# A change to a kernel

A Trainium2 kernel in raw Bass. Each change is traced through the code before it is run; then its result is given, and at the end why.

## The inputs

From the reference program:

~~~python
D_MODEL = 1024
BATCH = 1
SEQ = 512
DEPTH = 2
N_MIXERS = 2
N_POOL_GROUPS = 4
POOL_GROUP = D_MODEL // N_POOL_GROUPS
POOL_WINDOWS = (2, 4, 8, 16)
N_HEADS = 16
QK_NOPE = 64
QK_ROPE = 32
V_HEAD = 64
Q_LORA = D_MODEL // 4
KV_LORA = D_MODEL // 8
ROPE_THETA = 10000.0
D_FF = 11 * D_MODEL // 4
Q_BLOCK = 128
EPS = 1e-6
N_MOD = 9
N_POOL_LAYERS = (DEPTH + 1) // 2
N_MLA_LAYERS = DEPTH // 2
ATTN_SCALE = (QK_NOPE + QK_ROPE) ** -0.5
HEAD_DIM = 64
SB_HEADS = 8
SB_WIDTH = SB_HEADS * HEAD_DIM
NSA_HEADS = 8
NSA_KV_HEADS = 2
NSA_GROUP = NSA_HEADS // NSA_KV_HEADS
NSA_WIDTH = NSA_HEADS * HEAD_DIM
NSA_KV_WIDTH = NSA_KV_HEADS * HEAD_DIM
NSA_BRANCHES = 3
CMP_LEN = 32
CMP_STRIDE = 16
CMP_HIDDEN = 256
SEL_BLOCK = 64
SEL_TOP_N = 8
WINDOW = 512
NORM_EPS = 1e-6
FORCED_BONUS = 1e4
NEG_INF = -1e30
N_IN = 4 * SB_WIDTH + NSA_WIDTH + 6 * NSA_KV_WIDTH + NSA_BRANCHES * NSA_HEADS + NSA_WIDTH + 2 * D_MODEL
_drawn_inputs = setup_inputs
def setup_inputs(seed=0):
    out = dict(first_inputs(seed))
    for name, value in second_inputs(seed + 1).items():
        if name != "x":
            out[name + "_2"] = value
    return out
def setup_inputs(seed=0):
    import zlib
    import numpy as np
    out = dict(_drawn_inputs(seed))
    spreads = {}
    factors = {'pool_b': 3.956,
     'mla_q_norm': 6.183,
     'norm_g_2': 8.0,
     'q_norm_g_2': 8.0,
     'k_norm_g_2': 8.0,
     'cmp_pe_2': 8.0,
     'cmp_b1_2': 8.0}
    for name, (base, spread) in spreads.items():
        noise = np.random.default_rng([zlib.crc32(name.encode()), seed]).standard_normal(out[name].shape)
        drawn = base * np.exp(spread * noise) if base else spread * noise
        out[name] = __import__('jax').numpy.asarray(drawn.astype(out[name].dtype))
    for name, factor in factors.items():
        out[name] = (out[name] * factor).astype(out[name].dtype)
    return out
~~~

## The kernel

This version passes the check below. Parts that the changes do not touch are left out, as marked.

~~~python
from contextlib import ExitStack
import numpy as np
import concourse.bass as bass
from concourse import mybir
ALU = mybir.AluOpType
ACT = mybir.ActivationFunctionType
AXX = mybir.AxisListType.X
F32 = mybir.dt.float32
F32R = mybir.dt.float32r
I32 = mybir.dt.int32
P = 128
D = 1024
S = 512
# ... lines 14 to 17 left out
RAW, RING, LEAD = 2, 4, 2
# ... lines 19 to 22 left out
ATTN_SCALE = 96 ** -0.5
# ... lines 24 to 30 left out
        self.sem, self.values, self.planned, self.given = sem, {}, 0, 0
# ... lines 32 to 39 left out
    def at(self, label):
        return self.values[label]
    def give(self, instruction, label):
        self.given += 1
        assert self.values[label] == self.given, (label, self.values[label], self.given)
        instruction.then_inc(self.sem, 1)
# ... lines 46 to 50 left out
        self.tile, self.sem, self.count, self.free = tile, sem, 0, None
# ... lines 52 to 54 left out
class Chain:
    def __init__(self, engine, sem):
        self.engine, self.sem, self.n = engine, sem, 0
    def link(self, instruction):
        instruction.then_inc(self.sem, 1)
        self.n += 1
    def sync(self):
        self.engine.wait_ge(self.sem, self.n)
    def step(self, instruction):
        self.link(instruction)
        self.sync()
class Columns:
    def __init__(self):
        self.at, self.n = {}, 0
    def add(self, name, n):
        self.at[name] = self.n
# ... lines 71 to 81 left out
def kernel_program(nc, stream, ada, xT, params, consts, constsr, pool_band, mla_rope, rope_cst,
                   pos, w2, held, out, NU):
    col = param_columns()
    with ExitStack() as ctx:
        top = [(nc.sbuf_base + 63) // 64 * 64]
        def at(name, shape, dt=F32):
            size = 4 * int(np.prod(shape[1:]))
            made = nc.alloc_sbuf_tensor_at(name, shape, dt, offset=top[0])
            top[0] += (size + 31) // 32 * 32
            return made
# ... lines 92 to 101 left out
        std = at("std", [P, S])
        rstd_base = top[0]
        rstd = at("rstd", [P, S])
        ta_base = top[0]
        ta = at("ta", [P, 2, S])
        tb = at("tb", [P, 2, S])
# ... lines 108 to 148 left out
        square_tiles = [sq[:, 0], sq[:, 1], std[:], rstd[:], ta[:, 0], ta[:, 1], tb[:, 0], tb[:, 1]]
# ... lines 150 to 182 left out
        psum = ctx.enter_context(nc.psum_tensor("psum", [P, 8, S], F32))
        def sem(name):
            return ctx.enter_context(nc.semaphore(name))
# ... lines 186 to 196 left out
        hi_ready, lo_ready, lo_begun = sem("hi_ready"), sem("lo_ready"), sem("lo_begun")
# ... lines 198 to 201 left out
        prod = Signal(sem("products"))
        evac = Signal(sem("evacuated"))
        evac_hi = Signal(sem("evacuated_hi"))
        sq_ready = Signal(sem("squares"))
        sums = Signal(sem("sums"))
# ... lines 207 to 216 left out
        scaled = Signal(sem("scaled"))
        part_hi = Signal(sem("part_hi"))
        h_ready = Signal(sem("h_ready"))
        value = Signal(sem("values"))
        full = Signal(sem("h_in_full"))
        combined = Signal(sem("combined"))
        combined_hi = Signal(sem("combined_hi"))
        combined_lo = Signal(sem("combined_lo"))
        summed = Signal(sem("weights_summed"))
        added = sem("weights_added")
# ... lines 227 to 233 stand in the diff
        def bank(g):
            return psum[:, g % 4]
        class Cursor:
            u, g, d, r, added = 0, 4, 0, 0, 0
        cur = Cursor()
        source, home, negated = {}, {}, set()
        def plan_loads(first, end):
            for u in range(first, end):
                slot = raw_slots[cur.r % RAW]
                home[u] = (slot, slot.free, cur.d)
                source[u] = (slot.tile, slot.sem, slot.plan())
                slot.free = (lo_ready, u + 1)
# ... lines 246 to 261 left out
        FFNS = ("ffn0", "ffn1", "ffn2", "ffn3")
        def plan_pre(L):
            if L in FULL:
                if L == "ffn0":
                    sq_ready.plan(*[(L, "pre", c) for c in range(NC)])
                    x_squares.plan((L, "pre"))
                    sums.plan((L, "pre", NC - 1))
                else:
                    for c in (NC - 2, NC - 1):
                        x_squares.plan((L, "pre", c))
                        sums.plan((L, "pre", c))
# ... lines 273 to 278 left out
        def plan_post(L):
# ... lines 280 to 284 left out
            sums.plan((F, "y"), (F, "xy"), (F, "z"))
# ... lines 286 to 291 left out
        def plan_ffn(L):
# ... lines 293 to 306 left out
            if L == "ffn0":
                plan_loads(u, u + 2)
                for v, slot in ((u + 2, pair_slots[2]), (u + 3, pair_slots[0])):
                    home[v] = (slot, None, cur.d)
                    source[v] = (slot.tile, slot.sem, slot.plan())
                    slot.free = (lo_ready, v + 1)
# ... lines 313 to 317 left out
            for j in range(PAIRS):
# ... lines 319 to 330 left out
                plan_pair_load(L, j, "a21", z, d + 2, None, (lo_ready, u + 5))
                plan_pair_load(L, j, "a22", b, d + 3, None, (lo_ready, u + 6))
                plan_pair_load(L, j, "last", w, d + 3, u + 6, (lo_ready, u + 7))
# ... lines 334 to 372 left out
        def split_hi(act, u):
            if u >= own["units"]:
                return
            tile, ready, count = source[u]
            act.wait_ge(ready, count)
            if u >= RING:
                act.wait_ge(prod.sem, prod.at(("u", u - RING)))
            act.activation(w_hi[:, u % RING], tile, ACT.Copy,
                           scale=-1.0 if u in negated else 1.0).then_inc(hi_ready, 1)
        def split_lo(dve, u, early=False):
            if not early and (own["by_gpsimd"] <= u < own["ffn3", "u"] + LEAD or u >= own["by_gpsimd_2"] - LEAD):
                return
            if u == own["ffn3", "u"] + LEAD:
                dve.wait_ge(lo_ready, u)
            dve.wait_ge(hi_ready, u + 1)
            low = w_hi[:, u % RING].bitcast(F32)
            if u in negated:
                op = dve.scalar_tensor_tensor(out=w_lo[:, u % RING], in0=source[u][0], scalar=-1.0, in1=low,
                                              op0=ALU.mult, op1=ALU.subtract)
            else:
                op = dve.tensor_tensor(w_lo[:, u % RING], source[u][0], low, ALU.subtract)
            op.then_inc(lo_ready, 1)
        def low_gpsimd(pool, u):
            pool.wait_ge(hi_ready, u + 1)
            pool.tensor_tensor(w_lo[:, u % RING], source[u][0], w_hi[:, u % RING].bitcast(F32),
                               ALU.subtract).then_inc(lo_ready, 1)
        def lows_gpsimd(pool, first, end):
            pool.wait_ge(lo_ready, first)
            for u in range(first, end):
                low_gpsimd(pool, u)
# ... lines 403 to 407 left out
        def three_passes(pe, dst, weights, moving, first=True, last=True, skip=False):
# ... lines 409 to 423 left out
        def dense_first(pe, L, u, g, units, lag=0):
            first = range(units if lag == 0 else 3)
            pe.wait_ge(part_hi.sem, part_hi.at((L, 0)))
            for m in first:
                pe.wait_ge(lo_ready, u + m + 1)
# ... lines 429 to 435 left out
            for k in range(1, NC + lag):
                if k < NC:
                    pe.wait_ge(h_ready.sem, h_ready.at((L, k)))
                for m in range(units):
# ... lines 440 to 442 left out
                    if c == 0:
                        pe.wait_ge(lo_ready, u + m + 1)
# ... lines 445 to 449 left out
        def dense(pe, u, g):
            pe.wait_ge(lo_ready, u + 1)
# ... lines 452 to 462 left out
        def column_sums(pe, squares, b, place, first=False):
# ... lines 464 to 479 left out
        def first_squares_act(act):
            for c in range(NC):
                if c % 2 == 0:
                    act.wait_ge(x_loaded[c // 2], 16)
                sq_ready.give(act.activation(square_tiles[c], X[:, c], ACT.Square, scale=1.0 / 32), ("ffn0", "pre", c))
# ... lines 485 to 488 left out
            act.activation(silu_row[:, 0:S], psum[:, 0], ACT.Copy)
            act.activation(silu_row[:, S:D], psum[:, 1], ACT.Copy).then_inc(row_ready, 1)
            full_root_act(act, "ffn0")
        def first_squares_dve(dve, order):
            total = square_tiles[0]
            dve.wait_ge(sq_ready.sem, sq_ready.at(("ffn0", "pre", 0)))
            for c in range(1, NC):
                dve.wait_ge(sq_ready.sem, sq_ready.at(("ffn0", "pre", c)))
                op = dve.tensor_tensor(total, total, square_tiles[c], ALU.add)
                if c < NC - 1:
                    order.step(op)
                else:
                    x_squares.give(op, ("ffn0", "pre"))
        def full_root_act(act, L):
            act.wait_ge(sums.sem, sums.at((L, "pre", NC - 1)))
            roots.give(act.activation(stat[:, 3], sum_columns(4, 0), ACT.Sqrt, bias=eps[:, 0:1]), (L, "pre"))
        def full_pe(pe, L):
            pe.wait_ge(x_squares.sem, x_squares.at((L, "pre")))
            sums.give(column_sums(pe, square_tiles[0], 4, 0, first=True), (L, "pre", NC - 1))
        def gathered_pe(pe, L):
            for part, c in enumerate((NC - 2, NC - 1)):
                pe.wait_ge(x_squares.sem, x_squares.at((L, "pre", c)))
                sums.give(column_sums(pe, sq[:, part], 4, 0, first=(part == 0)), (L, "pre", c))
        def gather_dve(dve, order, L, c):
# ... lines 513 to 515 left out
            if c == 0:
                order.link(square(sq[:, 0]))
            elif c < NC - 1:
                order.step(square(sq[:, 1]))
                added = dve.tensor_tensor(sq[:, 0], sq[:, 0], sq[:, 1], ALU.add)
                if c < NC - 2:
                    order.step(added)
# ... lines 523 to 534 left out
        def pre_act(act, L, shift=None, between=None):
            for c in range(NC):
                act.wait_ge(scaled.sem, scaled.at((L, c)))
                if shift is None:
                    op = act.activation(h_hi[:, c], tb[:, c % 2], ACT.Copy)
                else:
                    op = act.activation(h_hi[:, c], tb[:, c % 2], ACT.Identity, bias=mod[:, shift, c:c + 1])
                part_hi.give(op, (L, c))
                if L in FFNS:
                    full.give(act.activation(h_full[:, c], tb[:, c % 2], ACT.Identity, bias=mod[:, shift, c:c + 1]),
# ... lines 545 to 551 left out
        def negate_act(act, L, c):
            act.wait_ge(full.sem, full.at((L, c)))
            act.activation(t_sum[:, T3, c // 2], h_full[:, c, HALF:S], ACT.Copy, scale=-1.0).then_inc(parts_negated, 1)
        def scale_dve(dve, L, c, columns):
# ... lines 556 to 559 left out
            scaled.give(dve.scalar_tensor_tensor(out=tb[:, c % 2], in0=X[:, c], scalar=columns[:, c:c + 1],
                                                 in1=psum[:, 5], op0=ALU.mult, op1=ALU.mult), (L, c))
        def low_dve(dve, L, c, shift):
            dve.wait_ge(part_hi.sem, part_hi.at((L, c)))
            if shift is None:
                op = dve.tensor_tensor(h_lo[:, c], tb[:, c % 2], h_hi[:, c].bitcast(F32), ALU.subtract)
            else:
                op = dve.scalar_tensor_tensor(out=h_lo[:, c], in0=tb[:, c % 2], scalar=mod[:, shift, c:c + 1],
                                              in1=h_hi[:, c].bitcast(F32), op0=ALU.add, op1=ALU.subtract)
            h_ready.give(op, (L, c))
        def column_dve(dve, own_order, to, gains, index, weight=1.0):
            dve.wait_ge(mod_biased, index - 1)
            own_order.step(dve.scalar_tensor_tensor(out=to[:], in0=mod[:, index], scalar=1.0, in1=gains,
                                                    op0=ALU.add, op1=ALU.mult))
            if weight != 1.0:
                own_order.step(dve.tensor_scalar(to[:], to[:], weight, None, ALU.mult))
        def pre_dve(dve, L, columns, shift=None):
# ... lines 577 to 582 left out
        def post_chunk_act(act, L, n, g, y, scale=1.0 / 32, bias=0.0):
            F = (L, "post")
            units_ahead = n == NC - 1 and ahead(L) is not None
            if units_ahead:
                split_hi(act, ahead(L))
# ... lines 588 to 596 left out
            to_y, to_z = ((std[:], tb[:, 0]) if n == 0 else (ta[:, 0], ta[:, 1]) if n == NC - 1
                          else (tile[:, 0], tile[:, 1]))
            act.activation(to_y, bank(g + n), ACT.Square, scale=scale, bias=bias).then_inc(sq_ready.sem, 1)
            if units_ahead:
                split_hi(act, ahead(L) + 1)
            act.activation(to_z, y(n), ACT.Square, scale=1.0 / 32).then_inc(sq_ready.sem, 1)
            if n == NC - 1:
                sq_ready.give_loop(F, 2 * NC)
        def post_chunk_dve(dve, own_order, L, n, g, y):
# ... lines 606 to 608 left out
            if units_ahead and L != "mla":
                split_lo(dve, ahead(L), early=True)
# ... lines 611 to 673 left out
        def post_act(act, L):
            F = (L, "post")
            act.wait_ge(sums.sem, sums.at((F, "y")))
# ... lines 677 to 679 left out
        def post_dve(dve, own_order, L, y, after, columns, shift):
# ... lines 681 to 684 left out
            dve.wait_ge(sums.sem, sums.at((F, "z")))
# ... lines 686 to 848 left out
        def pair_pe(pe, L, j):
            u = own[L, j]
            of_a, of_b, of_c = pair_banks(j)
            def product(r, b, moving, first):
                pe.wait_ge(lo_ready, u + r + 1)
# ... lines 854 to 884 left out
        def first_chunks_pe(pe, L, u0, g0):
            late = {2: (0, 1), 3: (2,), 4: (3,), 5: (4,), 6: (5,), 7: (6, 7)}
            def chunk(m, c):
                if c == 0:
                    pe.wait_ge(lo_ready, u0 + m + 1)
# ... lines 890 to 905 left out
        def ffn_pe(pe, L):
# ... lines 907 to 922 left out
            for k in range(24):
                n, m = divmod(k, 3)
                ks = range(8 * m, min(8 * m + 8, NF))
                pe.wait_ge(lo_ready, u1 + k + 1)
# ... lines 927 to 1000 left out
        def ffn_act(act, L, shift):
# ... lines 1002 to 1017 left out
            for q in range(2):
                combine_hi_act(act, L, (T2, T3)[q])
                if q == 0:
                    act.activation(t_sum[:, T4], t_sum[:, T2], ACT.Copy).then_inc(t2_copied, 1)
# ... lines 1022 to 1110 left out
        def combine_t4_dve(dve, L):
            dve.wait_ge(t2_copied, FFNS.index(L) + 1)
            combined.give(dve.tensor_tensor(t_sum[:, T4], t_sum[:, T4], h_full[:, 1:NC:2, 0:HALF], ALU.subtract), (L, T4))
        def combine_lo_dve(dve, L, x):
            dve.wait_ge(combined_hi.sem, combined_hi.at((L, x)))
            if x == T2:
                dve.wait_ge(t2_copied, FFNS.index(L) + 1)
# ... lines 1118 to 1216 left out
        def pool_pe(pe, L):
            u, g = own[L, "u"], own[L, "g"]
            for group in range(4):
                pair, half = divmod(group, 2)
                s = (u + pair) % RING
                pe.wait_ge(lo_ready, u + pair + 1)
# ... lines 1223 to 1276 left out
        def pool_dve(dve, own_order, L):
            b, scale = col.at["pool_b"], col.at["pool_scale"]
# ... lines 1279 to 1362 left out
        def softmax_act(act, L, A, extra):
            last = 4 * A["tasks"]
            def hi(k):
# ... lines 1366 to 1371 left out
                turned_hi.give(act.activation(
                    A["place"](0, t, rows, n, i),
                    psum[0:rows, 6 + k % 2, 0:n * P].rearrange("p (a n) -> p a n", n=P), ACT.Copy), (L, k))
# ... lines 1375 to 1391 left out
        def softmax_dve(dve, order, L, A, extra):
# ... lines 1393 to 1402 left out
            def scale(k):
# ... lines 1404 to 1407 left out
                order.step(dve.reciprocal(r, small[:, 2, k % 4:k % 4 + 1]))
# ... lines 1409 to 1423 left out
            for k in range(last):
                maximum(k + 1)
                scale(k)
# ... lines 1427 to 1439 left out
        def evac_split_act(act, g, hi, factor=1.0):
            act.wait_ge(prod.sem, prod.at(("g", g)))
            evac_hi.give(act.activation(hi, bank(g), ACT.Copy, scale=factor), g)
# ... lines 1443 to 1455 left out
        qr_hi = at("qr_hi", [P, 4, S], F32R)
        qr_lo = at("qr_lo", [P, 4, S], F32R)
# ... lines 1458 to 1463 left out
        lat = at("lat", [P, 4, S])
        mrope = at("mrope", [P, 2, S])
# ... lines 1466 to 1473 left out
        def plan_mla(L):
# ... lines 1475 to 1485 left out
            for n in ("nq", "nkv"):
                for signal in (sums, roots, inverses, spread):
                    signal.plan((L, n))
            part_hi.plan((L, "zeros"))
            for c in range(2):
                scaled.plan((L, "cq", c))
                part_hi.plan((L, "cq", c))
                h_ready.plan((L, "cq", c))
# ... lines 1494 to 1496 left out
            sums.plan((L, "rot", "k"))
# ... lines 1498 to 1507 left out
            for c in range(4):
                for signal in (sums, scaled, part_hi, h_ready):
# ... lines 1510 to 1583 left out
        def mla_extra(L):
            def product(pe, kind, p):
                g, u = own[L, "events"][kind, p], own[L, "unit_of"](kind, p)
                free_bank(pe, g)
                pe.wait_ge(lo_ready, u + 1)
# ... lines 1589 to 1604 left out
            def high(act, kind, p):
# ... lines 1606 to 1608 left out
                if kind == "v":
# ... lines 1610 to 1612 left out
                    evac_hi.give(act.activation(vt_hi[:, p % 2, :, 0:3:2, :], values_view(g), ACT.Copy), g)
                elif kind == "pv":
                    evac_split_act(act, g, on_hi[:, p])
                else:
                    act.wait_ge(prod.sem, prod.at(("g", g)))
                    for side, (rows, slot, hi, _) in enumerate(heads(kind, p)):
                        op = act.activation(hi[rows, slot], bank(g)[rows], ACT.Copy,
                                            scale=ATTN_SCALE if kind == "q" else 1.0)
                    evac_hi.give(op, g)
            def low(dve, kind, p):
# ... lines 1623 to 1630 left out
                else:
                    for rows, slot, hi, lo in heads(kind, p):
                        op = dve.scalar_tensor_tensor(out=lo[rows, slot], in0=bank(g)[rows],
                                                      scalar=ATTN_SCALE if kind == "q" else 1.0,
# ... lines 1635 to 1637 left out
            def run(eng, who, k, phase=0):
# ... lines 1639 to 1644 left out
                else:
                    t, i = divmod(k, 4)
                    p, at_ = t // 2, (t % 2, i)
                    if who == "act" and phase == 1 and k == 4 * 12 + 1:
                        split_hi(eng, own[L, "wo"])
# ... lines 1650 to 1669 left out
        def rope_sp(sp, L):
            for p in range(HEADS // 2):
                sp.wait_ge(h_ready.sem, h_ready.at((L, "rot", p // 2)))
                if p >= 2:
                    sp.wait_ge(scores.sem, scores.at((L, 4 * (2 * p - 3) + 3)))
                for t in (2 * p, 2 * p + 1):
                    src, to = ROPE_ROWS[t % 4]
                    for a, b in ((qt_hi, qr_hi), (qt_lo, qr_lo)):
                        sp.dma_start(a[to:to + 32, t % 4].bitcast(F32), b[src:src + 32, t // 4].bitcast(F32)).then_inc(rope_moved[p % 2], 16)
        ROTARY_BANKS = (7, 4)
        def rotary(r):
            return ta[:, r] if r < 2 else turned_q[:, r - 2]
        def mla_pe(pe, L):
            u, g = own[L, "u"], own[L, "g"]
            dense_first(pe, L, u, g, 4)
            for c in range(3):
                pe.wait_ge(sq_ready.sem, sq_ready.at((L, "n", c)))
                mm = column_sums(pe, (sq[:, 0], sq[:, 1], ta[:, 0])[c], (4, 4, 7)[c], 0, first=(c != 1))
                if c:
                    sums.give(mm, (L, ("nq", "nkv")[c - 1]))
            spread_pe(pe, (L, "nq"), 2, 6)
            spread_pe(pe, (L, "nkv"), 5, 5)
            pe.wait_ge(stage_loaded, own[L, "loaded"])
            pe.wait_ge(evac.sem, evac.at(("g", g + 3)))
            sums.give(pe.matmul(psum[:, 4], mconst[:], lat[:, 3], start=True, stop=True), (L, "rot", "k"))
            u, g = u + 4, g + 4
            pe.wait_ge(h_ready.sem, h_ready.at((L, "cq", 1)))
            pe.wait_ge(lo_ready, u + 1)
            for c in range(4):
                free_bank(pe, g + c)
                mm = three_passes(pe, bank(g + c), unit_blocks(u, (2 * c, 2 * c + 1)),
                                  chunks_of(cq_hi, cq_lo, (0, 1)))
# ... lines 1702 to 1708 stand in the diff
                          (L, "rot", r))
                if r == 1:
                    first_products(pe, "pe", -1)
            pe.wait_ge(scaled.sem, scaled.at((L, "rot", 3)))
            softmax_pe(pe, L, mla_attention, mla_extra(L))
            u, g = own[L, "wo"], own[L, "wog"]
            pe.wait_ge(evac.sem, evac.at(("g", own[L, "events"]["pv", 6])))
            for n in range(NC):
                pe.wait_ge(lo_ready, u + n + 1)
                free_bank(pe, g + n)
# ... lines 1719 to 1731 left out
        def split_value_act(act, label, src, hi, factor=1.0):
            act.wait_ge(scaled.sem, scaled.at(label))
            part_hi.give(act.activation(hi, src, ACT.Copy, scale=factor), label)
        def split_value_dve(dve, label, src, hi, lo):
            dve.wait_ge(part_hi.sem, part_hi.at(label))
            h_ready.give(dve.tensor_tensor(lo, src, hi.bitcast(F32), ALU.subtract), label)
        def mla_act(act, order, L):
            u, g = own[L, "u"], own[L, "g"]
            def zeros(c):
                tile = (qt_hi, qt_lo, kt_hi, kt_lo)[c // 2]
                rows, first = ((slice(96, 128), 0), (slice(0, 32), 1))[c % 2]
                act.activation(tile[rows, first:4:2], ones[rows, 0:1].unsqueeze(2).broadcast_to((32, 2, S)), ACT.Copy, scale=0.0)
            pre_act(act, L, 12, between=zeros)
            for tile in (vt_hi, vt_lo):
                op = act.activation(tile[:, :, :, 1, :].rearrange("p a b n -> p (a b) n"),
                                    ones[:, 0:1].unsqueeze(2).broadcast_to((P, 8, 64)), ACT.Copy, scale=0.0)
            part_hi.give(op, (L, "zeros"))
            act.dma_start(mrope[:], mla_rope).then_inc(stage_loaded, 16)
            act.dma_start(mconst[:], consts[:, PERM32 * P:(PERM32 + 1) * P]).then_inc(stage_loaded, 16)
            for c in range(3):
                act.wait_ge(evac.sem, evac.at(("g", g + c)))
                sq_ready.give(act.activation((sq[:, 0], sq[:, 1], ta[:, 0])[c], lat[:, c], ACT.Square,
                                             scale=1.0 / 16 if c < 2 else P ** -0.5), (L, "n", c))
            split_hi(act, u + 4)
            for n, b, row in (("nq", 4, 1), ("nkv", 7, 3)):
                act.wait_ge(sums.sem, sums.at((L, n)))
                roots.give(act.activation(stat[:, row], sum_columns(b, 0), ACT.Sqrt, bias=eps[:, 0:1]), (L, n))
# ... lines 1759 to 1775 stand in the diff
            out_act(act, L, u, g, y_mla_block)
        def out_act(act, L, u, g, y):
            preload(act, ACT.Sqrt)
            for n in range(NC):
                split_hi(act, u + n + LEAD)
                post_chunk_act(act, L, n, g, y)
            post_act(act, L)
        def rotate_dve(dve, order, label, src, cos, sin, swapped, dst):
            order.step(dve.tensor_tensor(dst, src, cos, ALU.mult))
            dve.wait_ge(sums.sem, sums.at(label))
            order.step(dve.tensor_tensor(std[:, :dst.shape[1]], swapped, sin, ALU.mult))
            scaled.give(dve.tensor_tensor(dst, dst, std[:, :dst.shape[1]], ALU.add), label)
        def mla_dve(dve, order, L):
            u, g = own[L, "u"], own[L, "g"]
            for k in range(3):
                dve.wait_ge(prod.sem, prod.at(("g", g + k)))
                evac.give(dve.tensor_copy(lat[:, k], bank(g + k)), ("g", g + k))
# ... lines 1793 to 1796 left out
            dve.wait_ge(prod.sem, prod.at(("g", g + 3)))
            evac.give(dve.tensor_copy(lat[:, 3], bank(g + 3)), ("g", g + 3))
            dve.wait_ge(spread.sem, spread.at((L, "nq")))
            for c in range(2):
                scaled.give(dve.scalar_tensor_tensor(out=ta[:, c], in0=lat[:, c], scalar=par[:, qn + c:qn + c + 1],
                                                     in1=psum[:, 6], op0=ALU.mult, op1=ALU.mult), (L, "cq", c))
            dve.wait_ge(spread.sem, spread.at((L, "nkv")))
            scaled.give(dve.scalar_tensor_tensor(out=tb[:, 0], in0=lat[:, 2], scalar=par[:, kn:kn + 1],
                                                 in1=psum[:, 5], op0=ALU.mult, op1=ALU.mult), (L, "kv"))
            for c in range(2):
                split_value_dve(dve, (L, "cq", c), ta[:, c], cq_hi[:, c], cq_lo[:, c])
# ... lines 1808 to 1842 stand in the diff
            split_lo(dve, u + 1)
            out_dve(dve, order, L, u, g, y_mla_block)
            follow(dve, order, L, y_mla_block)
        def out_dve(dve, order, L, u, g, y):
            post_columns(dve, order, L)
            for n in range(NC):
                split_lo(dve, u + n + LEAD)
                post_chunk_dve(dve, order, L, n, g, y)
        TAB = S + 32
        top[0] = region
        ya_hi = at("ya_hi", [P, 4, S], F32R)
# ... lines 1854 to 1968 left out
        def merged_a(n):
            return ma_first[:, n] if n < 4 else (ma_tail[:], std[:], zb[:, 0], zb[:, 1])[n - 4]
# ... lines 1971 to 1977 left out
        def plan_hybrid(l):
# ... lines 1979 to 2053 left out
            for n in range(ITEMS):
                sq_ready.plan((L, "n", n))
                sums.plan((L, "rot", n))
# ... lines 2057 to 2059 left out
            sums.plan((L, "n", 6), (L, "rot", 6))
# ... lines 2061 to 2125 left out
        def natural_pe(pe, u, g, per_unit, width, units_of, between=None):
            for m in range(units_of):
                if m and between is not None:
                    between(m)
                pe.wait_ge(lo_ready, u + m + 1)
# ... lines 2131 to 2217 left out
        def sb_act(act, order, L):
            def exps(m):
                if m < 16:
# ... lines 2221 to 2223 left out
                    for src, to in sb_spans(L, m):
                        order.link(act.activation(sb_t[:, to], src, ACT.Abs))
# ... lines 2226 to 2315 left out
                    pe.wait_ge(h_ready.sem, h_ready.at((L, "rot", 6)))
# ... lines 2317 to 2360 left out
        def merge_pe(pe, L, k):
            for x in range(MERGE_STEP * k, MERGE_STEP * (k + 1)):
# ... lines 2363 to 2365 left out
                if n == 0:
                    pe.wait_ge(lo_ready, u + 1)
# ... lines 2368 to 2393 left out
        def merge_low_dve(dve, u, part):
# ... lines 2395 to 2403 left out
            else:
                op.then_inc(lo_ready, 1)
        def merge_dve(dve, L, k):
# ... lines 2407 to 2413 left out
            for f in range(len(MERGE)):
                if f == 0 or MERGE[f - 1][2] != MERGE[f][2]:
                    part = k - 1 - MERGE_FIRST[f] // MERGE_STEP
                    if part in (0, 1):
                        if f == 0 and part == 0:
                            dve.wait_ge(lo_ready, own[L, "uf"] + LEAD)
# ... lines 2420 to 2486 left out
        def item_act(act, l, n):
            L, g = ("hy", l), own[("hy", l), "gb"] + B_Q + n
            act.wait_ge(prod.sem, prod.at(("g", g)))
            if n >= 2:
                act.wait_ge(sums.sem, sums.at((L, "rot", n - 2)))
# ... lines 2492 to 2505 left out
        def item_sine_dve(dve, order, L, n):
            dve.wait_ge(sums.sem, sums.at((L, "rot", n)))
# ... lines 2508 to 2510 left out
        def roots_act(act, L):
            act.wait_ge(sums.sem, sums.at((L, "rot", ITEMS - 1)))
# ... lines 2513 to 2525 left out
                pe.wait_ge(scaled.sem, scaled.at((L, "rot", n - 2)))
# ... lines 2527 to 2532 left out
                dve.wait_ge(h_ready.sem, h_ready.at((L, "rot", n - 2)))
                order.sync()
            dve.wait_ge(spread.sem, spread.at((L, "n", n)))
            scaled.give(dve.tensor_tensor(item_scaled(n), item(n)[1], psum[:, 6 + n % 2], ALU.mult), (L, "rot", n))
# ... lines 2537 to 2539 left out
            act.wait_ge(scaled.sem, scaled.at((L, "rot", n)))
# ... lines 2541 to 2548 left out
            dve.wait_ge(part_hi.sem, part_hi.at((L, "rot", n)))
# ... lines 2550 to 2571 left out
        def key_root_act(act, L):
            act.wait_ge(sums.sem, sums.at((L, "n", 6)))
# ... lines 2574 to 2588 left out
        def key_rotate_dve(dve, order, L):
# ... lines 2590 to 2592 left out
            dve.wait_ge(sums.sem, sums.at((L, "rot", 6)))
            order.step(dve.tensor_tensor(scratch, psum[:, 6, 0:32], rsin[:, S:S + 32], ALU.mult))
            scaled.give(dve.tensor_tensor(dst, dst, scratch, ALU.add), (L, "rot", 6))
        def key_hi_act(act, L):
            act.wait_ge(scaled.sem, scaled.at((L, "rot", 6)))
# ... lines 2598 to 2601 left out
            dve.wait_ge(part_hi.sem, part_hi.at((L, "rot", 6)))
# ... lines 2603 to 2608 left out
        def hybrid_pe(pe, l):
# ... lines 2610 to 2630 left out
            def hidden(kv, m):
# ... lines 2632 to 2636 left out
                pe.wait_ge(lo_ready, v + 1)
# ... lines 2638 to 2695 left out
            pe.wait_ge(h_ready.sem, h_ready.at((L, "rot", ITEMS - 1)))
            softmax_pe(pe, L, attention, nsa_extra(L))
            u, g = own[L, "uc"], own[L, "gc"]
            early = -g % 4
            pe.wait_ge(evac.sem, evac.at(("g", own[L, "ng", 6])))
            pe.wait_ge(lo_ready, u + early // 2 + 1)
# ... lines 2702 to 2708 left out
            for n in range(NC):
                pe.wait_ge(lo_ready, u + n // 2 + 1)
# ... lines 2711 to 2717 left out
            pe.wait_ge(lo_ready, u + 1)
# ... lines 2719 to 2725 left out
            for n in range(1, NC):
                pe.wait_ge(lo_ready, u + n + 1)
# ... lines 2728 to 2732 left out
        def hybrid_act(act, order, l, before):
# ... lines 2734 to 2736 left out
            if l == 1:
                split_hi(act, u + 2)
                full_root_act(act, L)
                split_hi(act, u + 3)
# ... lines 2741 to 2747 left out
            for c in range(8):
                split_hi(act, u + c + RING)
                if l == 0 and c == 1:
                    act.wait_ge(stage_loaded, own[L, "loaded0"])
                    part_hi.give(act.activation(crr[:], cload[:], ACT.Copy), "crr")
# ... lines 2753 to 2758 left out
                for rows, side in SIDES:
                    op = act.activation(sb_keys(c - 4)[0][rows, side], bank(g + c)[rows], ACT.Copy)
                evac_hi.give(op, g + c)
            for c in range(4):
                split_hi(act, u + 8 + c + RING)
# ... lines 2764 to 2766 left out
            for m in range(3):
                split_hi(act, u + 12 + m + RING)
            for t in range(4):
                act.wait_ge(prod.sem, prod.at(("g", g + 12 + t)))
                evac_hi.give(act.activation(
                    va_hi[:, t, :, 0:3:2, :], bank(g + 12 + t).rearrange("p (a b n) -> p a b n", a=4, b=2),
                    ACT.Copy), g + 12 + t)
# ... lines 2774 to 2780 left out
            def trig(k):
                act.wait_ge(scaled.sem, scaled.at((L, "angle", k)))
                value.give(act.activation((rsin, rcos)[k][:], flat((tb, sq)[k], TAB), ACT.Sin), (L, "trig", k))
# ... lines 2784 to 2792 left out
            def high(p):
                split_hi(act, u + p)
            part_hi.give(act.activation(pick[0:2 * ITEMS].rearrange("p (a b) -> p a b", b=64),
                                        ident[0:2 * ITEMS, 0:2 * ITEMS].unsqueeze(2).broadcast_to((2 * ITEMS, 2 * ITEMS, 64)),
                                        ACT.Copy), (L, "pick"))
# ... lines 2798 to 2805 left out
            split_value_act(act, (L, "f", 0), f_sum[0][:], f_hi[:])
            high(7)
            split_value_act(act, (L, "f", 1), f_sum[1][:], f1_hi[:])
# ... lines 2809 to 2834 left out
            for t in range(4):
                act.wait_ge(prod.sem, prod.at(("g", g + G_N + t)))
                evac_hi.give(act.activation(
                    nv[:, t, :, 0:4:3, :],
                    bank(g + G_N + t)[:, 0:256].rearrange("p (a b n) -> p a b n", a=2, b=2), ACT.Copy), g + G_N + t)
# ... lines 2840 to 2855 left out
            evac_hi.give(act.activation(vc[0:NCMP, 0:4:3, :],
                                        bank(g + G_W[1])[0:NCMP, 0:P].rearrange("p (a n) -> p a n", a=2),
                                        ACT.Copy), g + G_W[1])
# ... lines 2859 to 2861 left out
            for n in range(NC):
                if n % 2 == 0:
                    split_hi(act, u + n // 2 + LEAD)
                split_value_act(act, (L, "mg", n), sq[:, n % 2], mg_hi[:, n], 0.5)
            u = own[L, "ud"]
            preload(act, ACT.Sqrt)
            for n in range(NC):
                split_hi(act, u + n + LEAD)
        def tables_dve(dve, order, L):
            a, t = flat(ta, TAB), flat(pn, TAB)
            dve.wait_ge(stage_loaded, own[L, "loaded1"])
            order.step(dve.tensor_copy(a[:, 0:S], posi[:]))
            order.step(dve.tensor_reduce(t[:, 0:32], a[:, 0:S].rearrange("p (a b) -> p a b", b=16), AXX, ALU.add))
            order.link(dve.tensor_scalar(a[:, S + 31:S + 32], t[:, 31:32], 1.0 / 32, None, ALU.mult))
            order.step(dve.tensor_tensor(a[:, S:S + 31], t[:, 0:31], t[:, 1:32], ALU.add))
            order.step(dve.tensor_scalar(a[:, S:S + 31], a[:, S:S + 31], 1.0 / 32, None, ALU.mult))
            order.step(dve.tensor_scalar(a, a, rc[:, 0:1], None, ALU.mult))
# ... lines 2879 to 2883 left out
            for k in range(2):
                r = flat((tb, sq)[k], TAB)
                order.step(dve.tensor_scalar(t, a, 1 / two_pi, 0.25 * k, ALU.mult, ALU.add))
                order.step(dve.tensor_scalar(t, t, magic, None, ALU.add))
                order.step(dve.tensor_scalar(t, t, magic, None, ALU.subtract))
                order.step(dve.scalar_tensor_tensor(out=r, in0=t, scalar=-c1, in1=a, op0=ALU.mult, op1=ALU.add))
                order.step(dve.scalar_tensor_tensor(out=r, in0=t, scalar=-c2, in1=r, op0=ALU.mult, op1=ALU.add))
                order.step(dve.scalar_tensor_tensor(out=r, in0=t, scalar=-c3, in1=r, op0=ALU.mult, op1=ALU.add))
                if k:
                    order.step(dve.tensor_scalar(r, r, two_pi / 4, None, ALU.add))
                scaled.give(dve.tensor_scalar(r, r, 3.1415925, -3.1415925, ALU.min, ALU.max), (L, "angle", k))
            dve.wait_ge(value.sem, value.at((L, "trig", 1)))
            order.step(dve.tensor_scalar(rsin[:], rsin[:], rc[:, 1:2], None, ALU.mult))
        def hybrid_dve(dve, order, l):
# ... lines 2898 to 2904 left out
            order.link(dve.memset(va_hi[:, :, :, 1, :].bitcast(F32), 0.0))
            order.step(dve.memset(va_lo[:, :, :, 1, :].bitcast(F32), 0.0))
            for c in range(8):
                if c < 4:
# ... lines 2909 to 2911 left out
                    order.link(dve.memset(ka[rows, :, 1 - c // 2, 1 - side].bitcast(F32), 0.0))
                    if c < DVE_LOWS:
                        if c == 0:
                            dve.wait_ge(lo_ready, u + RING)
                        split_lo(dve, u + RING + c, early=True)
# ... lines 2917 to 2936 left out
            order.link(dve.memset(kcf[:], 0.0))
            order.link(dve.memset(kc_hi[:].bitcast(F32), 0.0))
            order.link(dve.memset(kc_lo[:].bitcast(F32), 0.0))
            scaled.give(dve.memset(vc[:].bitcast(F32), 0.0), (L, "vc"))
            order.step(dve.memset(halves[:], 0.0))
            order.link(dve.memset(halves[0:64, 10:11], 1.0))
            order.link(dve.memset(halves[64:128, 11:12], 1.0))
            c = col.at["q_norm_2"] + l
            order.link(dve.tensor_scalar(qgain[:], par[:, c:c + 1], 0.125, None, ALU.mult))
            order.sync()
            tables_dve(dve, order, L)
            for kv in range(2):
                dve.wait_ge(prod.sem, prod.at(("g", g + kv)))
                for side in range(2):
                    for odd in range(2):
                        op = dve.tensor_copy(zk[64 * odd:64 * odd + 64, kv, side],
                                             bank(g + kv)[64 * side:64 * side + 64, odd:S:2])
                        if side + odd < 2:
                            order.link(op)
                evac.give(op, ("g", g + kv))
            for kv in range(2):
                pe_col = col.at["cmp_pe"] + 32 * l + 16 * kv
                dve.wait_ge(evac.sem, evac.at(("g", g + kv)))
                for side in range(2):
                    for a in range(2):
# ... lines 2962 to 2968 left out
                        else:
                            order.link(op)
            for kv in range(2):
                split_value_dve(dve, (L, "f", kv), f_sum[kv][:], (f_hi, f1_hi)[kv][:], (f_lo, f1_lo)[kv][:])
# ... lines 2973 to 3003 left out
            for t in range(4):
                dve.wait_ge(evac_hi.sem, evac_hi.at(g + G_N + t))
                order.link(dve.tensor_tensor(
# ... lines 3007 to 3014 left out
            for t in range(4):
                op = dve.tensor_scalar(gt[:, t, 0:8], gt[:, t, 0:8], rc[:, 2 + t:3 + t], None, ALU.mult)
                if t < 3:
                    order.link(op)
# ... lines 3019 to 3053 left out
            for n in range(NC):
                split_lo(dve, u + n + LEAD)
# ... lines 3056 to 3066 left out
        plan_ffn("ffn3")
# ... lines 3068 to 3072 left out
        own["by_gpsimd"] = own["mla", "u"] + 2 * LEAD
        own["by_gpsimd_2"] = own[("hy", 0), "u"] + 2 * LEAD
        block = ctx.enter_context(nc.Block())
        @block.sync
        def _(sp):
# ... lines 3078 to 3093 left out
            for u in range(own["mla", "u"], own["ffn3", "u"]):
# ... lines 3095 to 3097 left out
            ffn_sp(sp, "ffn3")
            for u in range(own[("hy", 0), "u"], own["units"]):
                fetch(sp, u)
            for c in range(NC):
                sp.wait_ge(*stream_ready(last, c))
                sp.dma_start(out[:, c], X[:, c]).then_inc(stored, 16)
            sp.wait_ge(stored, 16 * NC)
        @block.gpsimd
        def _(pool):
            ffn_pool(pool, "ffn0")
# ... lines 3108 to 3114 stand in the diff
                if l:
                    lows_gpsimd(pool, first, by_dve)
                merge_units = own[("hy", l), "uf"] + LEAD
                lows_gpsimd(pool, by_dve + DVE_LOWS, merge_units)
                first = merge_units + MERGE_UNITS
            lows_gpsimd(pool, first, own["units"])
        @block.tensor
        def _(pe):
            pe.wait_ge(c_loaded, 32)
            ffn_pe(pe, "ffn0")
            pool_pe(pe, "pool")
# ... lines 3126 to 3128 left out
            ffn_pe(pe, "ffn3")
# ... lines 3130 to 3132 left out
        def _(act):
# ... lines 3134 to 3138 left out
            split_hi(act, 0)
            split_hi(act, 1)
# ... lines 3141 to 3145 left out
            ffn_act(act, "ffn3", 15)
            hybrid_act(act, order, 0, "ffn3")
            hybrid_act(act, order, 1, ("hy", 0))
        @block.vector
        def _(dve):
# ... lines 3151 to 3164 left out
            ffn_dve(dve, order, "ffn3", gains(1, 2), 15)
            hybrid_dve(dve, order, 0)
            hybrid_dve(dve, order, 1)
def mla_units(units, blocks, w_in, w_uq, w_uk, w_uv, w_o):
    f = np.float32
    rotary = np.tile(w_in[:, 384:416], (1, 4))
    latents = blocks(np.concatenate([w_in[:, :384], rotary], 1))
# ... lines 3172 to 3179 left out
def hybrid_units(units, blocks, w_in, cmp_w1, w_up_a, w_up_b, w_out):
# ... lines 3181 to 3192 left out
    def by_rows(m, per):
# ... lines 3194 to 3196 left out
        for k in range(0, NC, per):
            part = b[k:k + per].transpose(1, 0, 2).reshape(P, -1)
            made.append(np.concatenate([part, np.zeros((P, UNIT - part.shape[1]), f)], 1))
# ... lines 3200 to 3212 left out
def constants():
# ... lines 3214 to 3216 left out
    def rotation(width):
        m = np.zeros((P, P), f)
# ... lines 3219 to 3223 left out
    cmp_mask = np.zeros((P, 4, 32), f)
# ... lines 3225 to 3232 left out
    windows = np.zeros((4, S, S + 2 * EDGE), f)
    for g, w in enumerate((2, 4, 8, 16)):
        first, end = np.maximum(pos - w // 2, 0), np.minimum(pos + w // 2, S)
# ... lines 3236 to 3251 left out
def kernel(x, c, ada_w, ada_b, norm_g, ffn_w_in, ffn_w_out, pool_w, pool_b, pool_scale, mla_w_in,
# ... lines 3253 to 3263 left out
    def units(b):
        b = b.reshape(-1, P, P)
        n = -(-len(b) // 8)
        if len(b) % 8:
            b = np.concatenate([b, np.zeros((8 * n - len(b), P, P), f)])
# ... lines 3269 to 3272 left out
        first = units(np.stack([gate, up], 1)[:2])
# ... lines 3274 to 3303 left out
    gap = np.zeros((2, 2, P, 64), f)
# ... lines 3305 to 3316 left out
~~~

## The check

Each version is built for the chip and then run in the instruction-level simulator with its race detector on. The run must end, and the outputs must be finite and agree with the reference within bounds. A version can fail by a data race, a semaphore race, a deadlock, NaN or inf, wrong values, a read of memory that it has not written, or a refusal by the build. The simulator fills memory that was never written with NaN and refuses most reads of bytes that still belong to an earlier tile. The race detector takes semaphore waits and drains, with what follows from them, as order. Queue order serves between TensorE's matmuls and transposes, except in the row-tile case below; on another engine it does not order a compute instruction's write after an earlier compute instruction's read, whatever the distance. It also counts as data races, when nothing orders them, two engines on one PSUM bank and 32-partition quadrant, reads included; two matmuls from different row tiles of one tiling mode into one bank and quadrant; and two Pool instructions in which different Q7 cores both read or both write the same 16 partitions, the cores being counted from each operand's start partition. A wait on an engine's compute instruction covers its earlier compute instructions. Most reads of SBUF or PSUM bytes last written under another tensor's name are refused, padding included.

## Change 1, to the kernel above

~~~diff
--- before.py
+++ after.py
@@ -227,7 +227,7 @@
         snap = Signal(sem("products_kept"))
         joined = Signal(sem("products_joined"))
         parts_negated, odd_added = sem("parts_negated"), sem("odd_added")
-        t2_copied = sem("t2_copied")
+        t2_copied, rotary_copied = sem("t2_copied"), sem("rotary_copied")
         a_hi_ready = Signal(sem("a_hi_ready"))
         a_ready = Signal(sem("a_ready"))
         own = {}
@@ -1702,7 +1702,7 @@
                 prod.give(mm, ("u", u) if c == 3 else ("g", g + c))
             first_products = mla_extra(L)
             for r in range(4):
-                pe.wait_ge(evac.sem, evac.at(("g", g + r)))
+                pe.wait_ge(rotary_copied, r + 1)
                 if r:
                     pe.wait_ge(scaled.sem, scaled.at((L, "rot", r - 2 if r >= 2 else "k")))
                 sums.give(pe.matmul(psum[:, ROTARY_BANKS[r % 2]], mconst[:], rotary(r), start=True, stop=True),
@@ -1759,17 +1759,27 @@
             for c in range(2):
                 split_value_act(act, (L, "cq", c), ta[:, c], cq_hi[:, c])
             split_value_act(act, (L, "kv"), tb[:, 0], kv_hi[:])
+            u, g = u + 4, g + 4
+            def copy_rotary(r):
+                act.wait_ge(prod.sem, prod.at(("g", g + r)))
+                act.activation(rotary(r), bank(g + r), ACT.Copy, scale=ATTN_SCALE).then_inc(rotary_copied, 1)
+            split_hi(act, u + 1)
+            act.wait_ge(h_ready.sem, h_ready.at((L, "cq", 1)))
+            copy_rotary(0)
+            split_hi(act, u + 2)
+            copy_rotary(1)
             act.wait_ge(scaled.sem, scaled.at((L, "rot", "k")))
             for rows, first in ((slice(64, 96), 0), (slice(32, 64), 1)):
                 op = act.activation(kt_hi[rows, first:4:2], tb[rows, 1:2].broadcast_to((32, 2, S)), ACT.Copy)
             part_hi.give(op, (L, "rot", "k"))
-            u, g = u + 4, g + 4
-            for k in range(1, 5):
-                split_hi(act, u + k)
+            copy_rotary(2)
+            copy_rotary(3)
+            split_hi(act, u + 3)
             for r in range(4):
                 if r == 2:
                     mla_extra(L)(act, "act", -1)
-                split_value_act(act, (L, "rot", r), tb[:, r % 2], qr_hi[:, r])
+                split_value_act(act, (L, "rot", r), lat[:, r], qr_hi[:, r])
+            split_hi(act, u + 4)
             softmax_act(act, L, mla_attention, mla_extra(L))
             u, g = own[L, "wo"], own[L, "wog"]
             split_hi(act, u + 1)
@@ -1808,35 +1818,41 @@
             split_value_dve(dve, (L, "kv"), tb[:, 0], kv_hi[:], kv_lo[:])
             dve.wait_ge(stage_loaded, own[L, "loaded"])
             rotate_dve(dve, order, (L, "rot", "k"), lat[:, 3], mrope[:, 0], mrope[:, 1], psum[:, 4], tb[:, 1])
+            u, g = u + 4, g + 4
+            def by_cosine(r):
+                dve.wait_ge(rotary_copied, r + 1)
+                evac.give(dve.scalar_tensor_tensor(out=lat[:, r], in0=bank(g + r), scalar=ATTN_SCALE, in1=mrope[:, 0],
+                                                   op0=ALU.mult, op1=ALU.mult), ("g", g + r))
+            def by_sine(r):
+                dve.wait_ge(sums.sem, sums.at((L, "rot", r)))
+                order.step(dve.tensor_tensor((std, rstd)[r % 2][:], psum[:, ROTARY_BANKS[r % 2]], mrope[:, 1],
+                                             ALU.mult))
+                dve.wait_ge(evac.sem, evac.at(("g", g + r)))
+                scaled.give(dve.tensor_tensor(lat[:, r], lat[:, r], (std, rstd)[r % 2][:], ALU.add),
+                            (L, "rot", r))
+            dve.wait_ge(lo_ready, u + 1)
+            split_lo(dve, u + 1, early=True)
+            by_cosine(0)
+            by_cosine(1)
+            split_lo(dve, u + 2, early=True)
+            by_cosine(2)
+            by_cosine(3)
+            by_sine(0)
+            by_sine(1)
             dve.wait_ge(part_hi.sem, part_hi.at((L, "rot", "k")))
             for rows, first in ((slice(64, 96), 0), (slice(32, 64), 1)):
                 op = dve.tensor_tensor(kt_lo[rows, first:4:2], tb[rows, 1:2].broadcast_to((32, 2, S)),
                                        kt_hi[rows, first:4:2].bitcast(F32), ALU.subtract)
             h_ready.give(op, (L, "rot", "k"))
-            u, g = u + 4, g + 4
-            for r in range(4):
-                dve.wait_ge(prod.sem, prod.at(("g", g + r)))
-                evac.give(dve.tensor_scalar(rotary(r), bank(g + r), ATTN_SCALE, None, ALU.mult), ("g", g + r))
-            def by_cosine(r):
-                dve.wait_ge(evac.sem, evac.at(("g", g + r)))
-                dve.wait_ge(h_ready.sem, h_ready.at((L, "rot", r - 2 if r >= 2 else "k")))
-                order.link(dve.tensor_tensor(tb[:, r % 2], rotary(r), mrope[:, 0], ALU.mult))
-            def by_sine(r):
-                dve.wait_ge(sums.sem, sums.at((L, "rot", r)))
-                order.step(dve.tensor_tensor((std, rstd)[r % 2][:], psum[:, ROTARY_BANKS[r % 2]], mrope[:, 1],
-                                             ALU.mult))
-                scaled.give(dve.tensor_tensor(tb[:, r % 2], tb[:, r % 2], (std, rstd)[r % 2][:], ALU.add),
-                            (L, "rot", r))
-            for first in (0, 2):
-                by_cosine(first)
-                by_cosine(first + 1)
-                by_sine(first)
-                by_sine(first + 1)
-                if first == 2:
-                    dve.wait_ge(part_hi.sem, part_hi.at((L, "zeros")))
-                    mla_extra(L)(dve, "dve", -1)
-                for r in (first, first + 1):
-                    split_value_dve(dve, (L, "rot", r), tb[:, r % 2], qr_hi[:, r], qr_lo[:, r])
+            split_lo(dve, u + 3, early=True)
+            for r in (0, 1):
+                split_value_dve(dve, (L, "rot", r), lat[:, r], qr_hi[:, r], qr_lo[:, r])
+            dve.wait_ge(part_hi.sem, part_hi.at((L, "zeros")))
+            mla_extra(L)(dve, "dve", -1)
+            by_sine(2)
+            by_sine(3)
+            for r in (2, 3):
+                split_value_dve(dve, (L, "rot", r), lat[:, r], qr_hi[:, r], qr_lo[:, r])
             softmax_dve(dve, order, L, mla_attention, mla_extra(L))
             u, g = own[L, "wo"], own[L, "wog"]
             split_lo(dve, u)
@@ -3108,7 +3124,8 @@
             add_squares_gpsimd(pool, "pool")
             ffn_pool(pool, "ffn1")
             ffn_pool(pool, "ffn2")
-            lows_gpsimd(pool, own["by_gpsimd"], own["ffn3", "u"] + LEAD)
+            lows_gpsimd(pool, own["by_gpsimd"], own["by_gpsimd"] + 1)
+            lows_gpsimd(pool, own["by_gpsimd"] + 4, own["ffn3", "u"] + LEAD)
             ffn_pool(pool, "ffn3")
             for l in range(2):
                 by_dve = own[("hy", l), "u"] + RING
~~~

### Trace

1. The hunks in order.
- Line 230: adds the semaphore `rotary_copied`.
- `mla_pe`: the rotary matmul r now waits on `rotary_copied >= r + 1` instead of `evac ("g", g + r)`.
- `mla_act`: new `copy_rotary(r)` reads `bank(g + r)` and writes `rotary(r)` (`ta[:, 0]`, `ta[:, 1]`, `turned_q`). The `split_hi` calls for u+1..u+4 are spread out. `split_value_act` reads `lat[:, r]` instead of `tb[:, r % 2]`.
- `mla_dve`: the four evacuations go. `by_cosine` reads the bank, writes `lat[:, r]` and gives `evac`. `by_sine` adds into `lat[:, r]`. `split_lo` for u+1..u+3 moves to VectorE.
- GpSimd block: `lows_gpsimd` is split in two ranges, skipping three units.

2. Unit numbers. Call U = `own["mla", "u"] + 4`. With `LEAD = 2`, `own["by_gpsimd"] = own["mla", "u"] + 2 * LEAD` = U. GpSimd does unit U after `lo_ready >= U`, taking the count to U+1. VectorE waits `lo_ready >= u + 1` = U+1, then does U+1, U+2, U+3, reaching U+4. GpSimd's second call waits `lo_ready >= U+4` and resumes at U+4. Can two engines' increments meet one wait? Each hand-over has its wait, and each unit is done once, so the count stays one chain.

3. `hi_ready` order. ScalarE issues `split_hi` for U (before the hunk), U+1, U+2, U+3, U+4, the same sequence as before. Each waits `prod ("u", u - RING)`: U-3, U-2, U-1 come from `dense_first`. U+4 waits `("u", U)`, given at c == 3 of the product loop. `copy_rotary(3)` waits `prod.at(("g", g + 3))` while c == 3 gives `("u", u)`; the removed loop used the same `("g", g + 3)` label, so the plan resolves it. The aliasing lines are left out.

4. Signal order. `give` asserts the planned order.
- `evac`: g..g+3 ascending, after the four `lat` copies.
- `scaled`: "k", 0, 1, 2, 3.
- `part_hi`: "k", 0, 1, the `-1` extras, 2, 3.
- `h_ready`: "k", 0, 1, 2, 3.
The extras on VectorE came after rot 0 and 1's `split_value_dve` and before 2 and 3's, and they still do. They now precede `by_sine(2)`, which matters only if they give `scaled`; the printed `high` gives `evac_hi`, and the rest of `low` is left out.

5. Deadlock run. TensorE: four products, rot0 (`rotary_copied >= 1`), rot1 (`>= 2`, `scaled "k"`), `first_products`, rot2 (`>= 3`, `scaled` rot 0), rot3 (`>= 4`, `scaled` rot 1). ScalarE reaches copies 0 and 1 after `h_ready ("cq", 1)`, and copies 2 and 3 after `scaled "k"`; both are given before VectorE's new block. VectorE's `split_lo(U+1)` needs `hi_ready >= U+2`, which ScalarE gives before `copy_rotary(0)`. `split_lo(U+2)` needs `split_hi(U+2)`, whose load waits for the raw slot (`RAW = 2`) freed by `lo_ready >= U+1`, from GpSimd. `split_hi(U+3)` needs `lo_ready >= U+2`, given at the block's start. `by_cosine(0..3)` need only the copies, and `by_sine(0)`, `by_sine(1)` need rot0 and rot1. None of these waits points backwards.

6. The extras. `first_products` calls `free_bank(pe, g)` and waits `lo_ready >= u + 1` for its unit. The banks g..g+3 are released by `by_cosine(0..3)`, which depend on nothing after rot1. Units up to U+3 are finished by VectorE before its own extras: `split_lo(U+3)` needs `split_hi(U+3)`, issued before ScalarE's extras. Would a -1 product need U+4? `split_hi(U+4)` now follows `split_value_act` rot 3, which needs rot3, behind `first_products`; that would be a cycle. Unit U+4 reuses ring slot `(U+4) % 4`, so U..U+4 are five units over four slots. Which units the -1 products take is decided in lines left out, so the printed code shows no cycle.

7. PSUM. The Trainium skill, "PSUM — Partial Sum Buffer", states that two engines on one bank and quadrant collide, reads included. ScalarE's copy and VectorE's `by_cosine(r)` both read `bank(g + r)`; `dve.wait_ge(rotary_copied, r + 1)` orders them, and carries ScalarE's wait on `prod` with it. TensorE's later overwrite waits on `evac`, now given by the later reader. Bank 7 (rot0) and bank 4 (rot1) keep their `scaled` waits: rot2 after `by_sine(0)`, rot3 after `by_sine(1)`. Rot0's write to bank 7 follows ScalarE's "nkv" root read, since `rotary_copied` is incremented by a later ScalarE instruction, and such a wait covers the earlier ones.

8. ScalarE writes to `ta[:, 0]`, `ta[:, 1]`. Earlier readers are ScalarE's own `split_value_act ("cq", c)` and VectorE's `split_value_dve`. The new `act.wait_ge(h_ready.sem, h_ready.at((L, "cq", 1)))` covers VectorE's reads of both halves. Those instructions waited on `part_hi ("cq", c)`, so ScalarE's reads are covered through that chain. TensorE's `column_sums` read of `ta[:, 0]` is covered by the `sums` wait for "nkv". The allocation of `turned_q` is left out; its copies follow waits on `prod` and on `scaled "k"`, a VectorE instruction later than any the removed writes stood behind except the `kt_lo` pair.

9. VectorE writes to `lat[:, r]`. Same-engine earlier reads need a wait. `lat[:, 0..2]` were read by the "cq" and "kv" scalings, `lat[:, 3]` by the first step of `rotate_dve`; `order.step` there waits on a later VectorE instruction, covering all four. ScalarE's `Square` reads of `lat[:, 0..2]` precede the copies that increment `rotary_copied`. TensorE's matmul on `lat[:, 3]` is covered by the `sums "k"` wait in `rotate_dve`. Every reader is ordered before the write.

10. `by_sine`. The add reads `lat[:, r]` after `evac ("g", g + r)` and the sine product after `order.step`. Is the write to `std` in `by_sine(0)` ordered after the last add of `rotate_dve`, which reads `std`? `by_cosine(2)` waits `rotary_copied >= 3`, and that copy follows `act.wait_ge(scaled "k")`, which closes it. `by_sine(2)` rewrites `std` after `split_value_dve` rot 0 waited on `part_hi` rot 0, which followed `scaled` rot 0; `rstd` and rot 1 likewise.

11. Removed waits. The `h_ready` wait in the old `by_cosine` guarded `tb`, which the rotation no longer writes. `tb[rows, 1:2]` stays intact for the `kt_lo` subtract, which keeps `part_hi "k"`.

12. Operands and values. `by_cosine` takes one PSUM input, an immediate scalar and a float32 SBUF input. It computes bank × `ATTN_SCALE` × cosine, as before up to rounding. The copy applies `ATTN_SCALE`, the form already used in `evac_split_act`. `split_lo` writes `w_lo[:, u % RING]` after `hi_ready`, which carries `prod ("u", u - RING)`.

13. Weighing. No fault follows from the printed lines. The open items are the units taken by the -1 products with `split_hi(U+4)` delayed, and the storage under `turned_q`. The riskiest new access is VectorE reading `bank(g + r)` beside ScalarE, closed by `dve.wait_ge(rotary_copied, r + 1)`. The version should pass.

Verdict before the run: it passes the check (chance of passing: 77 in 100).

### Result

The version passed the check. It also gave the right result on a Trainium2 chip.

## Why change 1 passed

A near version failed with a data race:

~~~text
PsumBankConflict: PSUM bank conflict (core 0): DVE READ(psum) and the earlier Activation READ(psum) both use PSUM bank 0, partitions 0-31, and nothing orders them: the earlier instruction is Activation instruction #747 and engine DVE is only synchronized with Activation instructions through #746.
Prior Instruction I-22393 : ACT Activation wait:S[products]>=315 out=[dt.float32@ta_58_set:[[1024, 128], [1, 512]]] in=[dt.float32@psum_set:[[4096, 128], [1, 512]], 0, 0.10206207261596575, 0] func=ActivationFunctionType.Copy  update:S[rotary_copied]++1
[cut]
~~~

From that version to this one:

~~~diff
--- before.py
+++ after.py
@@ -1821,5 +1821,5 @@
             u, g = u + 4, g + 4
             def by_cosine(r):
-                dve.wait_ge(prod.sem, prod.at(("g", g + r)))
+                dve.wait_ge(rotary_copied, r + 1)
                 evac.give(dve.scalar_tensor_tensor(out=lat[:, r], in0=bank(g + r), scalar=ATTN_SCALE, in1=mrope[:, 0],
                                                    op0=ALU.mult, op1=ALU.mult), ("g", g + r))
~~~

The change gives each product bank two readers. ScalarE's `copy_rotary(r)` reads `bank(g + r)` into `rotary(r)`, and VectorE's `by_cosine(r)` reads the same bank into `lat[:, r]`. Before the change VectorE alone evacuated these banks.

The deciding rule comes from the check and from the Trainium skill, "PSUM — Partial Sum Buffer": two engines on one bank and 32-partition quadrant collide, read against read included. The line that keeps the two apart is `dve.wait_ge(rotary_copied, r + 1)`. The copy increments `rotary_copied` on completion and itself stands behind `prod ("g", g + r)`, so this one wait orders VectorE after both TensorE's write and ScalarE's read.

The near version had `dve.wait_ge(prod.sem, prod.at(("g", g + r)))` there. That guards the data but releases both readers at the same increment. The message shows it: the prior instruction I-22393 is a `Copy` from PSUM bank 0 into `ta_58_set` with scale 0.10206, which is `ATTN_SCALE`, updating `rotary_copied`; likely `copy_rotary(0)`. VectorE was synchronized with Activation only through #746 and the copy is #747. The VectorE read is not printed; it is likely `by_cosine(0)`. On a chip the same skill page reports an error status and mostly wrong data for colliding readers (not run for the near version).

The trace in hindsight. The forecast was right. Step 7 decided it: it found ScalarE's copy and `by_cosine(r)` reading one bank and closed the pair with `dve.wait_ge(rotary_copied, r + 1)`, the line the near version lacked.

Steps 3, 4, 6 and 8 rested on left-out lines: the `("g", g + 3)` label of `prod`, the signals given by `low`, the units taken by the -1 products, and the storage under `turned_q`. The result settles them: the label resolves, the `give` asserts hold, delaying `split_hi(act, u + 4)` closes no cycle, and the race detector found no unordered access to `turned_q`.

To carry over. When a change gives a PSUM bank a second reading engine, check that one reader waits on the other reader's completion; a shared wait on the matmul's semaphore orders the data but lets both reads meet on the same bank and quadrant.
